# A change to a kernel

A Trainium2 kernel in raw Bass. Each change is traced through the code before it is run; then its result is given, and at the end why.

## The inputs

From the reference program:

~~~python
D_MODEL = 1024
BATCH = 1
SEQ = 256
DEPTH = 1
CHUNK = 64
Q_BLOCK = 128
MEM_LEN = 256
D_MIX = D_MODEL
MLA_HEADS = 8
MLA_NOPE = 64
MLA_ROPE = 32
MLA_V = 64
MLA_WIDTH = MLA_HEADS * MLA_V
Q_LORA = 256
KV_LORA = 128
ROPE_THETA = 10000.0
CONV_CH = D_MIX - MLA_WIDTH
CONV_WIDTH = 31
IN_COLS = Q_LORA + KV_LORA + MLA_ROPE + 2 * CONV_CH
X_HEADS = 4
X_HEAD_DIM = D_MODEL // X_HEADS
N_EXPERTS = 32
TOP_K = 4
D_FF_EXPERT = D_MODEL
SWIGLU_LIMIT = 7.0
SWIGLU_ALPHA = 1.702
MOE_BLOCK = 256
NORM_EPS = 1e-5
MAX_OFFSET = 4096
kernel_name = "hybrid_mla_conformer_memxattn_moe"
_drawn_inputs = setup_inputs
def setup_inputs(seed: int = 0) -> dict:
    key = jax.random.key(seed)
    ks = jax.random.split(key, 32)
    f32 = jnp.float32
    L = DEPTH
    def w(k, shape, fan_in):
        return jax.random.normal(k, shape, f32) * (fan_in ** -0.5)
    def gain(k, shape):
        return 1.0 + 0.02 * jax.random.normal(k, shape, f32)
    def bias(k, shape):
        return 0.01 * jax.random.normal(k, shape, f32)
    x = jax.random.normal(ks[0], (BATCH, SEQ, D_MODEL), f32)
    mem = jax.random.normal(ks[1], (BATCH, MEM_LEN, D_MODEL), f32)
    offs = jax.random.randint(ks[2], (BATCH, 1), 0, MAX_OFFSET, dtype=jnp.int32)
    positions = offs + jnp.arange(SEQ, dtype=jnp.int32)[None, :]
    return {
        "x": x,
        "mem": mem,
        "positions": positions,
        "g_mix": gain(ks[3], (L, D_MODEL)),
        "w_in": w(ks[4], (L, D_MODEL, IN_COLS), D_MODEL),
        "g_q": gain(ks[5], (L, Q_LORA)),
        "w_uq": w(ks[6], (L, Q_LORA, MLA_HEADS * (MLA_NOPE + MLA_ROPE)), Q_LORA),
        "g_kv": gain(ks[7], (L, KV_LORA)),
        "w_ukv": w(ks[8], (L, KV_LORA, MLA_HEADS * (MLA_NOPE + MLA_V)), KV_LORA),
        "w_dw": w(ks[9], (L, CONV_WIDTH, CONV_CH), CONV_WIDTH),
        "b_dw": bias(ks[10], (L, CONV_CH)),
        "g_conv_ln": gain(ks[11], (L, CONV_CH)),
        "b_conv_ln": bias(ks[12], (L, CONV_CH)),
        "w_out": w(ks[13], (L, D_MIX, D_MODEL), D_MIX),
        "g_xattn": gain(ks[14], (L, D_MODEL)),
        "g_mem": gain(ks[15], (L, D_MODEL)),
        "w_xq": w(ks[16], (L, D_MODEL, D_MODEL), D_MODEL),
        "w_xkv": w(ks[17], (L, D_MODEL, 2 * D_MODEL), D_MODEL),
        "w_xo": w(ks[18], (L, D_MODEL, D_MODEL), D_MODEL),
        "g_ffn": gain(ks[19], (L, D_MODEL)),
        "w_router": w(ks[20], (L, D_MODEL, N_EXPERTS), D_MODEL),
        "b_router": bias(ks[21], (L, N_EXPERTS)),
        "w_up": w(ks[22], (L, N_EXPERTS, D_MODEL, 2 * D_FF_EXPERT), D_MODEL),
        "b_up": bias(ks[23], (L, N_EXPERTS, 2 * D_FF_EXPERT)),
        "w_down": w(ks[24], (L, N_EXPERTS, D_FF_EXPERT, D_MODEL), D_FF_EXPERT),
        "b_down": bias(ks[25], (L, N_EXPERTS, D_MODEL)),
        "g_final": gain(ks[26], (D_MODEL,)),
    }
def setup_inputs(seed=0):
    import zlib
    import numpy as np
    out = dict(_drawn_inputs(seed))
    spreads = {}
    factors = {'g_q': 4.188,
     'g_kv': 5.365,
     'b_conv_ln': 20.251,
     'g_xattn': 24.73,
     'b_up': 34.028,
     'b_down': 39.333,
     'g_final': 7.86,
     'b_dw': 8.0,
     'g_conv_ln': 7.451,
     'g_mem': 3.831,
     'g_ffn': 3.937,
     'b_router': 7.729}
    for name, (base, spread) in spreads.items():
        noise = np.random.default_rng([zlib.crc32(name.encode()), seed]).standard_normal(out[name].shape)
        drawn = base * np.exp(spread * noise) if base else spread * noise
        out[name] = __import__('jax').numpy.asarray(drawn.astype(out[name].dtype))
    for name, factor in factors.items():
        out[name] = (out[name] * factor).astype(out[name].dtype)
    return out
~~~

## The kernel

This version passes the check below. Parts that the changes do not touch are left out, as marked.

~~~python
import numpy as np
import concourse.bass as bass
from concourse import mybir
from contextlib import ExitStack
D = 1024
T = 256
M = 256
P = 128
KT = D // P
TT = T // P
CHUNK = 64
HEADS, NOPE, ROPE, VDIM = 8, 64, 32, 64
QK = NOPE + ROPE
Q_LORA, KV_LORA = 256, 128
CONV, TAPS = 512, 31
CT = CONV // P
TOK_COLS = Q_LORA + KV_LORA + ROPE
IN_COLS = TOK_COLS + 2 * CONV
XH, XD = 4, 256
E, TOPK, FF = 32, 4, 1024
CAP = 64
# ... lines 22 to 25 left out
GROUP = 2
UPS, DOWNS = 8 // GROUP, 4 // GROUP
RING, LOADS, CYCLE = 20 // GROUP, 12 // GROUP, 5
ABSENT = 4096.0
SLAB = 2 * D
NVEC = 15 + 4 * KT
BANK = 512
def trunk_jobs():
    jobs = [("u0", "a", "a"), ("rx", "v", "v"), ("u1", "v", "v"), ("cv0", "a", "v")]
# ... lines 35 to 40 left out
    jobs += [("cv3", "a", "v")]
    jobs += [(f"s0{i}", "v", "v") for i in range(2)]
    jobs += [(f"s1{i}", "v", "v") for i in range(4)]
# ... lines 44 to 52 stand in the diff
    jobs += [(f"xq{i}", "a", "a") for i in range(4)]
    jobs += [(f"xs{t}{g}", "v", "v") for t in range(2) for g in range(2)]
    jobs += [("xv3", "a", "a")]
    jobs += [(f"xp{t}{g}", "a", "a") for t in range(2) for g in range(2)]
# ... lines 57 to 67 stand in the diff
    fp32, i32, u32 = mybir.dt.float32, mybir.dt.int32, mybir.dt.uint32
# ... lines 69 to 72 left out
    with ctx:
        def sb(name, cols, dt=fp32):
            return ctx.enter_context(nc.sbuf_tensor(name, [P, cols], dt))
        def sem(name):
            return ctx.enter_context(nc.semaphore(name))
        ring = sb("ring", 20 * SLAB)
        def slab(i, n=1):
            return ring[:, i * SLAB:(i + n) * SLAB]
# ... lines 81 to 88 left out
        low, end = carve(KT * IN_COLS, [
# ... lines 90 to 92 left out
        high, end = carve(8 * SLAB, [
# ... lines 94 to 98 left out
        def part(name):
            base, n = low[name] if name in low else high[name]
            return ring[:, base:base + n]
# ... lines 102 to 110 left out
        q_tok = part("qtok").rearrange("p (a h n) -> p a h n", a=TT, h=HEADS)
        KTs = part("KT").rearrange("p (h t) -> p h t", h=HEADS)
        qTs = part("qT").rearrange("p (h t) -> p h t", h=HEADS)
# ... lines 114 to 124 stand in the diff
        sq4 = part("qtok")[:, 0:CT * T].rearrange("p (c t) -> p c t", c=CT)
        rstd_t = part("u")[:, 0:T]
        qT2 = slab(12).rearrange("p (k t) -> p k t", k=KT)
# ... lines 128 to 134 left out
        buf_x = sb("buf_x", TT * D)
# ... lines 136 to 139 left out
        xs = buf_x[:, :].rearrange("p (a n) -> p a n", a=TT)
        hT = buf_f[:, :].rearrange("p (k t) -> p k t", k=KT)
        yT = hT
        h2T = hT
        tT = hT
# ... lines 145 to 148 left out
        rows = buf_k[:, :].rearrange("p (a k q) -> p a k q", a=TT, k=KT)
        xT = buf_v[:, :].rearrange("p (k t) -> p k t", k=KT)
# ... lines 151 to 156 left out
        ident = sb("ident", P)
        ones = sb("ones", P)
        mean_w = sb("mean_w", P)
        before = sb("before", P)
        slot_row = sb("slot_row", P)
# ... lines 162 to 164 left out
        wr_sb = sb("wr_sb", KT * E)
        br_sb = sb("br_sb", E)
        bup_sb = sb("bup_sb", E * 2 * KT)
        channel_vecs = sb("channel_vecs", TAPS * CT + NVEC)
        taps = channel_vecs[:, 0:TAPS * CT]
        vecs = channel_vecs[:, TAPS * CT:]
        gmix_sb, gm_sb, gx_sb, gf_sb = (vecs[:, 15 + i * KT:15 + (i + 1) * KT] for i in range(4))
        small = sb("small", 72)
        stat, roots, newton, scrap = small[:, 0:48], small[:, 48:62], small[:, 62:64], small[:, 64:68]
# ... lines 174 to 178 left out
        meta_i = sb("meta_i", 2 * E, i32)
        cols = buf_v[:, D + 260:D + 264]
        gates2 = buf_m[:, 512:512 + TT * P].rearrange("p (a s) -> p a s", a=TT)
        passed = buf_v[:, D + 800:D + 804]
# ... lines 183 to 189 stand in the diff
        G_sb = buf_v[:, D + 288:D + 800]
        wr3 = wr_sb[:, :].rearrange("p (k e) -> p k e", k=KT)
        tab4 = table[:, :].rearrange("p (e c) -> p e c", c=4)
# ... lines 193 to 199 stand in the diff
        xg = buf_m[:, 0:512].rearrange("p (k s) -> p k s", k=KT)
# ... lines 201 to 204 left out
        low_banks = [ctx.enter_context(nc.psum_tensor(f"bank{i}", [P, BANK], fp32)) for i in range(4)]
        acc2 = [ctx.enter_context(nc.psum_tensor(f"total{t}", [P, D], fp32)) for t in range(TT)]
        banks = [b[:, :] for b in low_banks] + [acc2[t][:, n * BANK:(n + 1) * BANK] for t in range(TT) for n in range(2)]
# ... lines 208 to 212 left out
        for name, first, last in JOBS:
# ... lines 214 to 217 left out
        def bank_of(job):
            return banks[bank_no[job_at[job]]]
        def wait_full(eng, job):
            eng.wait_ge(full[full_at[job][0]], full_at[job][1])
        def wait_drained(eng, job):
            eng.wait_ge(drained[drained_at[job][0]], drained_at[job][1])
        names = ["x0", "x1", "mem", "memT", "pos", "by_channel", "xT0", "xT1", "xT2", "xT3", "wu0", "wu1", "wu2", "wu3",
                 "wc0", "wc1", "wc2", "wc3", "uq", "ukv", "wk0", "wk1", "wv", "wout", "wxq0", "wxq1", "wxo", "bdown", "router", "bup", "late"]
        loaded = {n: sem(f"loaded_{n}") for n in names}
        const_ready = sem("const_ready")
# ... lines 228 to 248 left out
        gate_sig = sem("conv_gate_sigmoid_ready")
# ... lines 250 to 255 stand in the diff
        yconv_ready = sem("conv_output_ready")
# ... lines 257 to 259 left out
        px_ready = sem("cross_probs_ready")
# ... lines 261 to 266 stand in the diff
        gates_ready = sem("gates_ready")
        table_ready = sem("ranks_and_gates_in_table")
        group_in = [sem(f"slabs{i * GROUP}_to_{i * GROUP + GROUP - 1}_in") for i in range(RING)]
        p2_ready = sem("onehot_for_gather_ready")
        p2b_ready = sem("onehot_for_combine_ready")
        pt_full = sem("transposed_onehot_full")
        pt_copied = sem("transposed_onehot_copied")
        g_full = sem("gathered_rows_full")
        g_copied = sem("gathered_rows_copied")
        x_full = sem("gathered_columns_full")
        xg_ready = sem("gathered_columns_ready")
        up_steps = sem("up_slabs_used")
# ... lines 279 to 301 left out
        down_v = w_down
        def slot_of(at):
            return at % RING
        def group(slot):
            return slab(slot * GROUP, GROUP)
        WIDE = GROUP * SLAB
        def krowsq(i):
# ... lines 309 to 319 stand in the diff
            sp.dma_start(channel_vecs[:, :], by_channel).then_inc(loaded["by_channel"], 16)
# ... lines 321 to 323 left out
            for t in range(TT):
                sp.dma_start(xs[:, t, :], x[0, t * P:(t + 1) * P, :]).then_inc(loaded[f"x{t}"], 16)
# ... lines 326 to 349 left out
            def load_up(e, at, i):
                slot = slot_of(at + i)
                sp.dma_start(group(slot), up_v[e, :, i * WIDE:(i + 1) * WIDE]).then_inc(group_in[slot], 16)
# ... lines 353 to 359 stand in the diff
            wait_drained(sp, "w11")
# ... lines 361 to 372 left out
            for h in range(2):
                sp.dma_start(y_sb[h * 64:h * 64 + E, :], b_down[0, :, h * BANK:(h + 1) * BANK]).then_inc(loaded["bdown"], 16)
            load_up(1, LOADS, 2)
            load_up(1, LOADS, 3)
            sp.dma_start(gfin, g_final.rearrange("(a n) -> a n", a=1).broadcast_to([P, D])).then_inc(loaded["late"], 16)
            wait_drained(sp, "meta")
            def last_block(e):
                extra = sp.value_load(meta_i[0:1, bass.ds(e, 1)], min_val=0, max_val=T // CAP - 1)
# ... lines 381 to 389 stand in the diff
                    n2 = last_block(e - 2)
                    for i in range(DOWNS):
                        sp.wait_ge(up_steps, n2 * UPS + (DOWNS + i + 1))
                        load_up(e, j * LOADS, i)
                    for i in range(DOWNS, UPS):
                        sp.wait_ge(down_steps, n2 * DOWNS + (i - DOWNS + 1))
                        load_up(e, j * LOADS, i)
                    n1 = last_block(e - 1)
                    for i in range(DOWNS):
                        sp.wait_ge(up_steps, n1 * UPS + (i + 1))
# ... lines 400 to 405 left out
        def _(pool):
            g = nc.gpsimd
            steps = [0]
            def done(ins):
                steps[0] += 1
                ins.then_inc(const_ready, 1)
                pool.wait_ge(const_ready, steps[0])
            done(g.memset(eps[:, :], EPS))
# ... lines 414 to 423 stand in the diff
                                 base=0, pattern=[[1, E]], channel_multiplier=-1))
            done(g.tensor_copy(sel32[0:E, 0:E], ident[0:E, 0:E]))
# ... lines 426 to 462 left out
            with pool.Fori(0, E) as e:
                extra = pool.value_load(meta_i[0:1, bass.ds(e, 1)], min_val=0, max_val=T // CAP - 1)
                first = pool.value_load(meta_i[0:1, bass.ds(e + E, 1)], min_val=0, max_val=E + T * TOPK // CAP)
# ... lines 466 to 482 left out
        def _(act):
# ... lines 484 to 489 left out
            def root(dst, src, n):
# ... lines 491 to 496 stand in the diff
                act.wait_ge(loaded[f"x{i}"], 16)
                a.activation(part("qT")[:, i * D:(i + 1) * D], xs[:, i, :], ACT.Square,
                             accum_out=stat[:, i:i + 1]).then_inc(x_squares, 1)
# ... lines 500 to 536 left out
            def value_job(i):
                job = f"xv{i}"
                n, t = divmod(i, 2)
                wait_full(act, job)
                drain(job, a.activation(vm[:, n, t * BANK:(t + 1) * BANK], bank_of(job)[:, :], ACT.Copy))
# ... lines 542 to 562 left out
            for i in range(4):
                job = f"qT{i}"
                wait_full(act, job)
                drain(job, a.activation(qTs[0:QK, 2 * i:2 * i + 2, :].rearrange("p h t -> p (h t)"),
# ... lines 567 to 569 left out
            a.activation(part("S0"), part("S0"), ACT.Exp, scale=float(QK) ** -0.5).then_inc(e_ready, 1)
            act.wait_ge(s_ready, 2)
            a.activation(part("S1"), part("S1"), ACT.Exp, scale=float(QK) ** -0.5).then_inc(e_ready, 1)
            for i in range(4):
                key_job(i)
# ... lines 575 to 588 stand in the diff
            wait_full(act, "var")
            root(rstd_t, bank_of("var")[:, 0:T], 1)
# ... lines 591 to 594 left out
            for t in range(TT):
                wait_drained(act, f"w{t}1")
                a.activation(slab(13)[:, t * D:(t + 1) * D], xs[:, t, :], ACT.Square,
                             accum_out=stat[:, 8 + t:9 + t]).then_inc(x1_squares, 1)
# ... lines 599 to 617 left out
            for i in range(4):
                job = f"xo{i}"
                wait_full(act, job)
                drain(job, a.activation(oT2[:, 2 * i:2 * i + 2, :].rearrange("p k t -> p (k t)"),
# ... lines 622 to 624 left out
            a.activation(rows[:, 0].rearrange("p k q -> p (k q)"), xs[:, 0, :], ACT.Square,
                         accum_out=stat[:, 10:11]).then_inc(x2_squares, 1)
            act.wait_ge(x2_squares, 1)
            root(roots[:, 10:11], stat[:, 10:11], D)
            for n in range(2):
# ... lines 630 to 646 stand in the diff
            wait_drained(act, "meta")
# ... lines 648 to 662 stand in the diff
                with act.Fori(0, act.snap(extra + 1)) as r:
                    b = act.snap(first + r)
                    a.activation(scrap[:, 3:4], eps[:, 0:1], ACT.Sigmoid)
                    act.wait_ge(up_steps, b * UPS + UPS)
                    a.activation(U_sb[:, 0:BANK], banks[0], ACT.Copy).then_inc(u_by_a, 1)
                    act.wait_ge(glu_ready, b * 2 + 1)
                    a.activation(sig[:, 0:4, :], A_sb[:, 0:4, 0, :], ACT.Sigmoid, scale=ALPHA).then_inc(sig_ready, 1)
                    act.wait_ge(pt_full, b + 2)
                    a.activation(PT2[:, :], banks[0][:, 0:T], ACT.Copy)
                    a.activation(gslot, banks[0][:, T:T + 1], ACT.Copy).then_inc(pt_copied, 1)
# ... lines 673 to 679 stand in the diff
            a.activation(scrap[:, 1:2], eps[:, 0:1], ACT.Sqrt)
            for t in range(TT):
                act.wait_ge(total_ready, t + 1)
                a.activation(buf_f[:, t * D:(t + 1) * D], acc2[t][:, :], ACT.Square,
                             accum_out=stat[:, 12 + t:13 + t]).then_inc(fin_squares, 1)
# ... lines 685 to 687 left out
        def _(dve):
# ... lines 689 to 708 left out
            def free(job, ins):
                ins.then_inc(drained["v"], 1)
            def bc(ap, n):
                return ap.unsqueeze(2).broadcast_to([ap.shape[0], ap.shape[1], n])
            def gained(i):
                dve.wait_ge(loaded[f"xT{i}"], 16)
                v.tensor_tensor(hT[:, 2 * i:2 * i + 2, :], xT[:, 2 * i:2 * i + 2, :], bc(gmix_sb[:, 2 * i:2 * i + 2], T),
                                ALU.mult).then_inc(h_ready, 1)
            def on_diagonal(dst, c):
                for t in range(TT):
                    v.tensor_scalar(dst[:, t, :], ident[:, :], stat[:, c + t:c + t + 1], None, ALU.mult).then_inc(diag_ready, 1)
            dve.wait_ge(loaded["by_channel"], 16)
# ... lines 721 to 727 stand in the diff
                link(v.tensor_scalar(ang[:, t, :], freq, pos_f[:, t:t + 1], None, ALU.mult))
# ... lines 729 to 828 left out
            mx, sm = stat[:, 24:32], stat[:, 32:48]
            for t, S, keys, per in ((0, S0, P, 4), (1, S1, T, 2)):
# ... lines 831 to 836 left out
                wait_drained(dve, f"s{t}{HEADS // per - 1}")
                link(v.tensor_reduce(mx, S, AX.X, ALU.max))
                v.tensor_tensor(S, S, bc(mx, keys), ALU.subtract).then_inc(s_ready, 1)
            for t, S in ((0, S0), (1, S1)):
# ... lines 841 to 856 stand in the diff
            wait_drained(dve, "mean")
# ... lines 858 to 968 left out
            free("rank", v.scalar_tensor_tensor(pos_v, bank_of("rank")[:, 0:2 * E].rearrange("p (a e) -> p a e", a=TT),
                                                ABSENT, pick, ALU.add, ALU.mult))
            wait_full(dve, "count")
            free("count", v.tensor_tensor(over[0:E, :], limits[0:E, :],
                                          bank_of("count")[0:E, 0:1].broadcast_to([E, T // CAP - 1]), ALU.is_lt))
# ... lines 974 to 977 left out
            free("meta", v.tensor_tensor(meta_i[0:1, :], bank_of("meta")[0:1, 0:2 * E], e_base[0:1, :], ALU.add))
# ... lines 979 to 983 left out
            for t in range(TT):
                v.tensor_tensor(hit[t], hit[t], bc(top4[:, t, :], E), ALU.mult).then_inc(top_ready, 1)
# ... lines 986 to 988 left out
            v.tensor_copy(gate_v, gate).then_inc(table_ready, 1)
# ... lines 990 to 995 stand in the diff
                for t in range(TT):
                    v.tensor_scalar(P2v[:, t, :], slot_row[:, :], cols[:, t:t + 1], None, ALU.is_equal).then_inc(p2_ready, 1)
            def onehot_for_combine(b):
# ... lines 999 to 1005 stand in the diff
                extra = dve.value_load(meta_i[0:1, bass.ds(e, 1)], min_val=0, max_val=T // CAP - 1)
                first = dve.value_load(meta_i[0:1, bass.ds(e + E, 1)], min_val=0, max_val=E + T * TOPK // CAP)
                v.tensor_copy(bcol, bup_sb[:, bass.ds(e * (2 * KT), 2 * KT)]).then_inc(bcol_ready, 1)
                with dve.Fori(0, dve.snap(extra + 1)) as r:
# ... lines 1010 to 1012 left out
                    dve.wait_ge(up_steps, b * UPS + UPS)
                    v.tensor_copy(U_sb[:, BANK:2 * BANK], banks[1]).then_inc(u_by_v, 1)
                    dve.wait_ge(bcol_ready, e + 1)
                    for i in range(2):
# ... lines 1017 to 1026 left out
                        dve.wait_ge(lin_ready, b * 2 + (i + 1))
                        v.scalar_tensor_tensor(lin, lin, 1.0, glu, ALU.add, ALU.mult).then_inc(prod_ready, 1)
# ... lines 1029 to 1034 stand in the diff
                v.scalar_tensor_tensor(out_sb[:, t, :], acc2[t][:, :], stat[:, 12 + t:13 + t], gfin, ALU.mult,
                                       ALU.mult).then_inc(fin_ready, 1)
        @block.tensor
        def _(pe):
            t_ = nc.tensor
            def begin(job):
                i = job_at[job]
                same = [j for j in range(i) if bank_no[j] == bank_no[i]]
                if same:
                    wait_drained(pe, JOBS[same[-1]][0])
# ... lines 1045 to 1051 stand in the diff
                    pe.wait_ge(diag_ready, TT)
                    end("rx", t_.matmul(begin("rx")[:, 0:T], ones[:, :], part("PT1")[:, 0:T], start=True, stop=True))
# ... lines 1054 to 1072 left out
            def key_job(i):
                b = begin(f"xk{i}")
                for j in range(2):
                    for k in range(KT):
                        pe.wait_ge(loaded[f"wk{k // 4}"], 16)
                        at = (2 * i + j) * P
# ... lines 1079 to 1081 left out
            def value_job(i):
                b = begin(f"xv{i}")
                a, n = divmod(i, 2)
                pe.wait_ge(loaded["wv"], 16)
                for k in range(KT):
                    ins = t_.matmul(b[:, :], mT[:, k, a * P:(a + 1) * P], wv_sb[:, k, n * BANK:(n + 1) * BANK],
                                    start=k == 0, stop=k == KT - 1)
                end(f"xv{i}", ins)
# ... lines 1090 to 1146 left out
            for i in range(4):
# ... lines 1148 to 1151 left out
                end(f"s1{i}", ins)
# ... lines 1153 to 1190 stand in the diff
                    t_.matmul(wb[t, n][:, :], yT[:, k, t * P:(t + 1) * P], wout_sb[:, k, n * BANK:(n + 1) * BANK],
# ... lines 1192 to 1196 left out
            pe.wait_ge(const_ready, N_CONST)
# ... lines 1198 to 1217 left out
            def residual_transposes(jobs, t):
                for i in range(2):
                    b = begin(f"{jobs}{t}{i}")
                    for k in range(4):
                        at = (4 * i + k) * P
# ... lines 1223 to 1228 left out
            for i in range(4):
                b = begin(f"xq{i}")
                for j in range(2):
                    for k in range(KT):
                        wait_drained(pe, f"h2T1{k // 4}")
                        pe.wait_ge(loaded[f"wxq{k // 4}"], 16)
                        at = (2 * i + j) * P
# ... lines 1236 to 1279 left out
            def columns(t, i):
                wait_drained(pe, f"wo{t}{i}")
                b = begin(f"tT{t}{i}")
                for k in range(4):
                    at = (4 * i + k) * P
                    ins = t_.transpose(b[:, k * P:(k + 1) * P], xs[:, t, at:at + P], ident[:, :])
                end(f"tT{t}{i}", ins)
            def logits(t):
                b = begin(f"lg{t}")
                for k in range(KT):
# ... lines 1290 to 1298 stand in the diff
            columns(0, 0)
# ... lines 1300 to 1302 left out
            columns(1, 0)
# ... lines 1304 to 1315 stand in the diff
            b = begin("rank")
# ... lines 1317 to 1322 left out
            b = begin("meta")
            wait_drained(pe, "count")
# ... lines 1325 to 1332 stand in the diff
                    for h in range(2):
                        ins = t_.matmul(banks[bank][h * 64:(h + 1) * 64, :], P2v[:, a, h * 64:(h + 1) * 64],
                                        rows[:, a, 4 * h:4 * h + 4, :], start=a == 0, stop=a == 1)
                ins.then_inc(g_full, 1)
            def gather_columns(b, bank):
# ... lines 1338 to 1340 left out
                ins.then_inc(x_full, 1)
            def combine(last=False):
                for a in range(TT):
                    for h in range(2):
                        ins = t_.matmul(banks[4 + 2 * a + h], PT2[h * 64:(h + 1) * 64, a * P:(a + 1) * P],
# ... lines 1346 to 1361 stand in the diff
            def up_slabs(n, turn, j):
                for k in range(KT):
                    i, part = divmod(k, GROUP)
                    at = j * LOADS + i
                    if part == 0:
                        wait_loaded(turn, at)
                    w = group(slot_of(at))[:, part * SLAB:(part + 1) * SLAB]
                    for c in range(2):
                        for h in range(2):
                            ins = t_.matmul(banks[c][h * 64:(h + 1) * 64, :], xg[:, k, :],
                                            w[:, h * FF + c * BANK:h * FF + (c + 1) * BANK],
# ... lines 1373 to 1384 stand in the diff
                                        group(slot_of(at))[:, part * D + h * BANK:part * D + (h + 1) * BANK],
# ... lines 1386 to 1394 stand in the diff
                    up_slabs(n, turn, j)
                    pe.wait_ge(y_ready, n + 1)
                    pe.wait_ge(pt_copied, n + 1)
                    combine()
                    pe.wait_ge(u_by_a, n + 1)
                    for f in range(4):
                        ins = t_.transpose(banks[2][:, f * P:(f + 1) * P], U_sb[:, f * P:(f + 1) * P], ident[:, :])
                    ins.then_inc(t_full, 1)
                    pe.wait_ge(u_by_v, n + 1)
                    for f in range(4, KT):
                        ins = t_.transpose(banks[3][:, (f - 4) * P:(f - 3) * P], U_sb[:, f * P:(f + 1) * P], ident[:, :])
# ... lines 1406 to 1425 stand in the diff
            pe.wait_ge(y_ready, blocks + 1)
            pe.wait_ge(pt_copied, blocks + 1)
# ... lines 1428 to 1458 left out
~~~

## The check

Each version is built for the chip and then run in the instruction-level simulator with its race detector on. The run must end, and the outputs must be finite and agree with the reference within bounds. A version can fail by a data race, a semaphore race, a deadlock, NaN or inf, wrong values, a read of memory that it has not written, or a refusal by the build. The simulator fills memory that was never written with NaN and refuses most reads of bytes that still belong to an earlier tile. The race detector takes semaphore waits and drains, with what follows from them, as order. Queue order serves between TensorE's matmuls and transposes, except in the row-tile case below; on another engine it does not order a compute instruction's write after an earlier compute instruction's read, whatever the distance. It also counts as data races, when nothing orders them, two engines on one PSUM bank and 32-partition quadrant, reads included; two matmuls from different row tiles of one tiling mode into one bank and quadrant; and two Pool instructions in which different Q7 cores both read or both write the same 16 partitions, the cores being counted from each operand's start partition. A wait on an engine's compute instruction covers its earlier compute instructions. Most reads of SBUF or PSUM bytes last written under another tensor's name are refused, padding included.

## Change 1, to the kernel above

~~~diff
--- before.py
+++ after.py
@@ -44,9 +44,8 @@
     jobs += [(f"xk{i}", "a", "a") for i in range(4)]
     jobs += [(f"pT0{i}", "a", "a") for i in range(2)]
     jobs += [(f"pT1{i}", "a", "a") for i in range(4)]
-    jobs += [(f"o{t}", "v", "v") for t in range(2)]
     jobs += [("xv0", "a", "a")]
-    jobs += [(f"oT{t}", "v", "v") for t in range(2)]
+    jobs += [(f"oT{k}", "a", "a") for k in range(4)]
     jobs += [("mean", "v", "v"), ("var", "a", "v"), ("xv1", "a", "a"), ("xv2", "a", "a")]
     jobs += [(f"w{t}{n}", "v", "v") for t in range(2) for n in range(2)]
     jobs += [("h2T00", "v", "v"), ("h2T01", "v", "v"), ("h2T10", "v", "v"), ("h2T11", "v", "v")]
@@ -57,11 +56,10 @@
     jobs += [(f"xo{i}", "a", "a") for i in range(4)]
     jobs += [("wo00", "v", "v"), ("wo01", "v", "v"), ("wo10", "v", "v"), ("tT00", "v", "v"), ("tT01", "v", "v")]
     jobs += [("lg0", "v", "v"), ("tT10", "v", "v"), ("wo11", "v", "v"), ("tT11", "v", "v"), ("lg1", "v", "v")]
-    jobs += [(f"rw{t}{n}", "a", "a") for t in range(2) for n in range(2)]
     jobs += [("rank", "v", "v"), ("count", "v", "v"), ("meta", "v", "v"), ("gT", "a", "a")]
     return jobs
 TAIL_BANKS = {"wo00": 0, "wo01": 1, "wo10": 2, "wo11": 3, "tT00": 4, "tT01": 5, "lg0": 6, "tT10": 0, "tT11": 1,
-              "lg1": 2, "rw00": 4, "rw01": 5, "rw10": 6, "rw11": 7, "rank": 3, "count": 0, "meta": 1, "gT": 0}
+              "lg1": 2, "rank": 3, "count": 0, "meta": 1, "gT": 2}
 def build_program(nc, x, mem, positions, g_mix, w_in, g_q, w_uq, g_kv, w_ukv, w_dw, b_dw, g_conv_ln,
                   b_conv_ln, w_out, g_xattn, g_mem, w_xq, w_xkv, w_xo, g_ffn, w_router, b_router,
                   w_up, b_up, w_down, b_down, g_final, x_t, mem_t, by_channel, out):
@@ -114,11 +112,10 @@
         Vs = part("V").rearrange("p (a n) -> p a n", a=TT)
         S0 = part("S0").rearrange("p (h k) -> p h k", h=HEADS)
         S1 = part("S1").rearrange("p (h k) -> p h k", h=HEADS)
-        PT0 = part("PT0").rearrange("p (h q) -> p h q", h=HEADS)
-        PT1 = part("PT1").rearrange("p (h a q) -> p h a q", h=HEADS, a=TT)
+        PT_early = part("PT1").rearrange("p (h q) -> p h q", h=HEADS)
+        PT_late = part("PT0").rearrange("p (h q) -> p h q", h=HEADS)
         z = part("z").rearrange("p (c t) -> p c t", c=CT)
         acc = part("acc").rearrange("p (c t) -> p c t", c=CT)
-        o_tok = part("S0").rearrange("p (a n) -> p a n", a=TT)
         rtmp = part("S1")[:, 0:4 * HEADS * 16].rearrange("p (i h j) -> p i h j", i=4, h=HEADS)
         ktmp = part("S1")[:, 512:512 + 4 * TT * 16].rearrange("p (i a j) -> p i a j", i=4, a=TT)
         ttmp = part("S0")[:, 0:8 * TT * 16].rearrange("p (i a j) -> p i a j", i=8, a=TT)
@@ -183,7 +180,6 @@
         cap_row = buf_v[:, D + 804:D + 808]
         bcol = buf_v[:, D + 264:D + 280]
         P2 = buf_v[:, D:D + TT * P]
-        P2b = buf_x[:, 0:TT * P]
         PT2 = wr_sb
         gslot = buf_v[:, D + 256:D + 257]
         gcol = buf_v[:, D + 258:D + 260]
@@ -193,7 +189,7 @@
         bup4 = bup_sb[:, :].rearrange("p (e h j) -> p e h j", e=E, h=2)
         bcol2 = bcol.rearrange("p (h j) -> p h j", h=2)
         P2v = P2.rearrange("p (a s) -> p a s", a=TT)
-        P2bv = P2b.rearrange("p (a s) -> p a s", a=TT)
+        P2bv = [mean_w[:, 0:P], channel_vecs[:, 0:P]]
         out_sb = buf_x[:, :].rearrange("p (a n) -> p a n", a=TT)
         U_sb = buf_f[:, 0:1024]
         A_sb = buf_f[:, 1024:2048].rearrange("p (j h t) -> p j h t", j=KT, h=2)
@@ -250,6 +246,7 @@
         q_ready = sem("rotated_q_ready")
         s_ready = sem("mla_scores_ready")
         e_ready = sem("mla_exp_ready")
+        p_ready = sem("mla_probabilities_ready")
         zsq_ready = sem("conv_squares_ready")
         ln_ready = sem("conv_layernorm_ready")
         lnsig_ready = sem("conv_swish_sigmoid_ready")
@@ -261,6 +258,9 @@
         x2_squares = sem("x2_squares_summed")
         x2_scale = sem("x2_scale_ready")
         half_ready = sem("x2_half_mean_ready")
+        rows_ready = sem("expert_rows_ready")
+        first_slab = sem("first_slab_of_first_expert_used")
+        head_in = sem("first_slab_of_second_down_in")
         top_ready = sem("top_values_ready")
         topexp_ready = sem("top_exp_ready")
         picks_ready = sem("picks_ready")
@@ -309,11 +309,9 @@
             return part("PT0")[:, i * T:(i + 1) * T]
         @block.sync
         def _(sp):
-            xt_v = x_t.rearrange("p (k t) -> p k t", k=KT)
             wu_v = w_in[:, 0:KT * TOK_COLS].rearrange("p (k n) -> p k n", k=KT)
             wc_v = w_in[:, KT * TOK_COLS:].rearrange("p (c k n) -> p c k n", c=CT, k=KT)
             def load_pair(i):
-                sp.dma_start(xT[:, 2 * i:2 * i + 2, :], xt_v[:, 2 * i:2 * i + 2, :]).then_inc(loaded[f"xT{i}"], 16)
                 sp.dma_start(wu_sb[:, 2 * i:2 * i + 2, :], wu_v[:, 2 * i:2 * i + 2, :]).then_inc(loaded[f"wu{i}"], 16)
             def load_conv(c):
                 sp.dma_start(wc_sb[:, c], wc_v[:, c]).then_inc(loaded[f"wc{c}"], 16)
@@ -353,7 +351,7 @@
             def load_down(e, at, i):
                 slot = slot_of(at + UPS + i)
                 sp.dma_start(group(slot), down_v[e, :, i * WIDE:(i + 1) * WIDE]).then_inc(group_in[slot], 16)
-            wait_drained(sp, "oT1")
+            wait_drained(sp, "oT3")
             sp.wait_ge(yconv_ready, 1)
             for i in range(DOWNS):
                 load_down(0, 0, i)
@@ -381,9 +379,13 @@
                 first = sp.value_load(meta_i[0:1, bass.ds(e + E, 1)], min_val=0, max_val=E + T * TOPK // CAP)
                 return sp.snap(first + extra)
             n1 = last_block(0)
-            for i in range(DOWNS):
-                sp.wait_ge(up_steps, n1 * UPS + (i + 1))
-                load_down(1, LOADS, i)
+            head = slot_of(LOADS + UPS)
+            sp.wait_ge(first_slab, n1 + 1)
+            sp.dma_start(slab(head * GROUP), down_v[1, :, 0:SLAB]).then_inc(head_in, 16)
+            sp.wait_ge(up_steps, n1 * UPS + 1)
+            sp.dma_start(slab(head * GROUP + 1), down_v[1, :, SLAB:2 * SLAB]).then_inc(group_in[head], 16)
+            sp.wait_ge(up_steps, n1 * UPS + 2)
+            load_down(1, LOADS, 1)
             with sp.Fori(0, (E - 2) // CYCLE) as turn:
                 for j in range(2, 2 + CYCLE):
                     e = turn * CYCLE + j
@@ -414,10 +416,10 @@
             done(g.memset(ident[:, :], 0.0))
             done(g.affine_select(out=ident[:, :], in_=ident[:, :], compare_op=ALU.not_equal, fill=1.0,
                                  base=0, pattern=[[-1, P]], channel_multiplier=1))
+            done(g.memset(ones[:, :], 1.0))
+            done(g.memset(mean_w[:, :], 1.0 / CONV))
             for j in range(16):
                 done(g.memset(freq[:, j:j + 1], float(np.float32(ROPE_THETA) ** np.float32(-2.0 * j / ROPE))))
-            done(g.memset(ones[:, :], 1.0))
-            done(g.memset(mean_w[:, :], 1.0 / CONV))
             done(g.affine_select(out=before[:, :], in_=ones[:, :], compare_op=ALU.is_gt, fill=0.0,
                                  base=0, pattern=[[1, P]], channel_multiplier=-1))
             done(g.affine_select(out=sel32[0:E, E:2 * E], in_=ones[0:E, 0:E], compare_op=ALU.is_gt, fill=0.0,
@@ -491,6 +493,9 @@
                 a.activation(dst, src, ACT.Sqrt, bias=eps[:, 0:1], scale=1.0 / n).then_inc(root_ready, 1)
             def drain(job, ins):
                 ins.then_inc(drained["a"], 1)
+            xt_v = x_t.rearrange("p (k t) -> p k t", k=KT)
+            for i in range(4):
+                act.dma_start(xT[:, 2 * i:2 * i + 2, :], xt_v[:, 2 * i:2 * i + 2, :]).then_inc(loaded[f"xT{i}"], 16)
             act.wait_ge(const_ready, 1)
             a.activation(scrap[:, 0:1], eps[:, 0:1], ACT.Sqrt)
             for i in range(TT):
@@ -575,14 +580,19 @@
             for i in range(2):
                 job = f"pT0{i}"
                 wait_full(act, job)
-                drain(job, a.activation(PT0[:, 4 * i:4 * i + 4, :].rearrange("p h q -> p (h q)"),
-                                        bank_of(job)[:, :], ACT.Copy))
+                drain(job, a.activation(PT_early[:, 4 * i:4 * i + 4, 0:P],
+                                        bank_of(job)[:, :].rearrange("p (h q) -> p h q", h=4), ACT.Copy))
             for i in range(4):
                 job = f"pT1{i}"
+                early, g = i < 2, i % 2
+                dst = PT_early[:, 4 * g:4 * g + 4, P:T] if early else PT_late[:, 4 * g:4 * g + 4, :]
                 wait_full(act, job)
-                drain(job, a.activation(PT1[:, 2 * i:2 * i + 2].rearrange("p h a q -> p (h a q)"),
-                                        bank_of(job)[:, :], ACT.Copy))
+                drain(job, a.activation(dst, bank_of(job)[:, :].rearrange("p (h q) -> p h q", h=4), ACT.Copy))
             value_job(0)
+            for k in range(4):
+                job = f"oT{k}"
+                wait_full(act, job)
+                drain(job, a.activation(yT[:, k, :], bank_of(job)[:, 0:T], ACT.Copy))
             wait_drained(act, "mean")
             a.activation(sq4, acc, ACT.Square).then_inc(zsq_ready, 1)
             a.activation(scrap[:, 3:4], eps[:, 0:1], ACT.Sqrt)
@@ -630,17 +640,17 @@
                 wait_drained(act, f"wo1{n}")
                 a.activation(rows[:, 1, 4 * n:4 * n + 4].rearrange("p k q -> p (k q)"), xs[:, 1, n * BANK:(n + 1) * BANK],
                              ACT.Square, accum_out=stat[:, (14, 11)[n]:(15, 12)[n]]).then_inc(x2_squares, 1)
+                if n == 0:
+                    act.wait_ge(x2_scale, 1)
+                    a.activation(rows[:, 0].rearrange("p k q -> p (k q)"), xs[:, 0, :], ACT.Copy,
+                                 scale=stat[:, 10:11]).then_inc(rows_ready, 1)
             act.wait_ge(x2_squares, 3)
             act.wait_ge(half_ready, 1)
             a.activation(roots[:, 11:12], stat[:, 11:12], ACT.Sqrt, bias=stat[:, 15:16], scale=1.0 / D).then_inc(root_ready, 1)
             a.activation(scrap[:, 2:3], eps[:, 0:1], ACT.Exp)
             act.wait_ge(x2_scale, 2)
-            for t in range(TT):
-                for n in range(2):
-                    job = f"rw{t}{n}"
-                    wait_full(act, job)
-                    drain(job, a.activation(rows[:, t, 4 * n:4 * n + 4].rearrange("p k q -> p (k q)"), bank_of(job)[:, :],
-                                            ACT.Copy, scale=stat[:, 10 + t:11 + t]))
+            a.activation(rows[:, 1].rearrange("p k q -> p (k q)"), xs[:, 1, :], ACT.Copy,
+                         scale=stat[:, 11:12]).then_inc(rows_ready, 1)
             act.wait_ge(top_ready, 1)
             a.activation(stat[:, 16:16 + TT * TOPK], stat[:, 16:16 + TT * TOPK], ACT.Exp).then_inc(topexp_ready, 1)
             a.activation(scrap[:, 0:1], eps[:, 0:1], ACT.Copy).then_inc(y_ready, 1)
@@ -648,15 +658,9 @@
             def gathered(b, bank):
                 act.wait_ge(g_full, b + 1)
                 a.activation(G_sb, banks[bank], ACT.Copy).then_inc(g_copied, 1)
-            def gathered_columns(b, bank):
-                act.wait_ge(x_full, b + 1)
-                a.activation(xg.rearrange("p (h c) s -> p c h s", h=2),
-                             banks[bank].rearrange("p (c h s) -> p c h s", c=4, h=2), ACT.Copy).then_inc(xg_ready, 1)
             gathered(0, 2)
-            gathered_columns(0, 3)
             wait_full(act, "gT")
-            a.activation(PT2[:, 0:P], bank_of("gT")[:, 0:P], ACT.Copy).then_inc(pt_copied, 1)
-            drain("gT", a.activation(PT2[:, P:T], bank_of("gT")[:, P:T], ACT.Copy))
+            a.activation(PT2[:, :], bank_of("gT")[:, 0:T], ACT.Copy).then_inc(pt_copied, 1)
             with act.Fori(0, E) as e:
                 extra = act.value_load(meta_i[0:1, bass.ds(e, 1)], min_val=0, max_val=T // CAP - 1)
                 first = act.value_load(meta_i[0:1, bass.ds(e + E, 1)], min_val=0, max_val=E + T * TOPK // CAP)
@@ -673,7 +677,6 @@
                     act.wait_ge(glu_ready, b * 2 + 2)
                     a.activation(sig[:, 4:8, :], A_sb[:, 4:8, 0, :], ACT.Sigmoid, scale=ALPHA).then_inc(sig_ready, 1)
                     gathered(b + 1, 1)
-                    gathered_columns(b + 1, 0)
                     act.wait_ge(down_steps, b * DOWNS + DOWNS)
                     act.wait_ge(pt_copied, b + 2)
                     a.activation(y_sb, banks[2], ACT.Copy, scale=gslot).then_inc(y_ready, 1)
@@ -721,7 +724,7 @@
             gained(0)
             gained(1)
             dve.wait_ge(loaded["pos"], 16)
-            dve.wait_ge(const_ready, 19)
+            dve.wait_ge(const_ready, 21)
             link(v.tensor_copy(pos_f, pos_i))
             ang = ttmp[:, 0]
             for t in range(TT):
@@ -841,16 +844,9 @@
                 dve.wait_ge(e_ready, t + 1)
                 link(v.tensor_reduce(sm[:, 8 * t:8 * t + 8], S, AX.X, ALU.add))
             link(v.reciprocal(sm, sm))
+            for t, S, keys in ((0, S0, P), (1, S1, T)):
+                v.tensor_tensor(S, S, bc(sm[:, 8 * t:8 * t + 8], keys), ALU.mult).then_inc(p_ready, 1)
             conv_taps((2, taps_of[6:]), (3, taps_of))
-            for t in range(TT):
-                wait_full(dve, f"o{t}")
-                free(f"o{t}", v.tensor_tensor(o_tok[:, t, :].rearrange("p (h n) -> p h n", h=HEADS),
-                                              bank_of(f"o{t}")[:, :].rearrange("p (h n) -> p h n", h=HEADS),
-                                              bc(sm[:, 8 * t:8 * t + 8], VDIM), ALU.mult))
-            for t in range(TT):
-                wait_full(dve, f"oT{t}")
-                free(f"oT{t}", v.tensor_copy(yT[:, 0:4, t * P:(t + 1) * P],
-                                             bank_of(f"oT{t}")[:, :].rearrange("p (k q) -> p k q", k=4)))
             dve.wait_ge(conv_step, conv_n[0])
             wait_full(dve, "mean")
             free("mean", v.tensor_tensor(acc, acc, bank_of("mean")[:, 0:T].unsqueeze(1).broadcast_to([P, CT, T]), ALU.subtract))
@@ -990,6 +986,12 @@
             v.tensor_copy(gates2[:, :, 64:64 + E], gate).then_inc(gates_ready, 1)
             wait_drained(dve, "meta")
             dve.wait_ge(loaded["bup"], 16)
+            gain = gf_sb.rearrange("p (h c) -> p c h", h=2).unsqueeze(3).broadcast_to([P, 4, 2, CAP])
+            def gathered_columns(b, bank):
+                dve.wait_ge(x_full, b + 1)
+                v.tensor_tensor(xg.rearrange("p (h c) s -> p c h s", h=2),
+                                banks[bank].rearrange("p (c h s) -> p c h s", c=4, h=2), gain, ALU.mult).then_inc(xg_ready, 1)
+            gathered_columns(0, 3)
             def onehot_for_gather(b):
                 dve.wait_ge(g_full, b)
                 dve.wait_ge(cols_ready, b + 1)
@@ -999,7 +1001,7 @@
                 dve.wait_ge(pt_full, b + 1)
                 dve.wait_ge(cols_ready, b + 1)
                 for t in range(TT):
-                    v.tensor_scalar(P2bv[:, t, :], slot_row[:, :], cols[:, t:t + 1], None, ALU.is_equal).then_inc(p2b_ready, 1)
+                    v.tensor_scalar(P2bv[t], slot_row[:, :], cols[:, t:t + 1], None, ALU.is_equal).then_inc(p2b_ready, 1)
                 v.tensor_copy(gcol, cols[:, 2:4]).then_inc(p2b_ready, 1)
             v.tensor_copy(newton[:, 0:1], eps[:, 0:1]).then_inc(p2b_ready, 1)
             with dve.Fori(0, E) as e:
@@ -1029,6 +1031,7 @@
                         dve.wait_ge(prod_ready, b * 2 + (i + 1))
                         dve.wait_ge(sig_ready, b * 2 + (i + 1))
                         v.tensor_tensor(actT[:, js, :], lin, sig[:, js, :], ALU.mult).then_inc(act_ready, 1)
+                    gathered_columns(b + 1, 0)
             dve.wait_ge(loaded["late"], 16)
             for t in range(TT):
                 rstd(f"out{t}", 12 + t, D, 1)
@@ -1045,7 +1048,7 @@
                 return bank_of(job)
             def end(job, ins):
                 ins.then_inc(full[full_at[job][0]], 1)
-            pe.wait_ge(const_ready, 20)
+            pe.wait_ge(const_ready, 4)
             ub = [begin(f"u{t}") for t in range(TT)]
             for k in range(KT):
                 if k == 6:
@@ -1153,38 +1156,34 @@
             wait_drained(pe, "rm")
             for i in range(4):
                 key_job(i)
-            pe.wait_ge(e_ready, 1)
+            pe.wait_ge(p_ready, 1)
             for i in range(2):
                 b = begin(f"pT0{i}")
                 for h in range(4):
                     ins = t_.transpose(b[:, h * P:(h + 1) * P], S0[:, 4 * i + h, :], ident[:, :])
                 end(f"pT0{i}", ins)
-            pe.wait_ge(e_ready, 2)
+            pe.wait_ge(p_ready, 2)
             for i in range(4):
                 b = begin(f"pT1{i}")
+                a, g = divmod(i, 2)
+                for h in range(4):
+                    ins = t_.transpose(b[:, h * P:(h + 1) * P], S1[:, 4 * g + h, a * P:(a + 1) * P], ident[:, :])
+                end(f"pT1{i}", ins)
+            value_job(0)
+            wait_drained(pe, "pT13")
+            for k in range(4):
+                b = begin(f"oT{k}")
                 for h in range(2):
-                    for a in range(2):
-                        ins = t_.transpose(b[:, (2 * h + a) * P:(2 * h + a + 1) * P],
-                                           S1[:, 2 * i + h, a * P:(a + 1) * P], ident[:, :])
-                end(f"pT1{i}", ins)
-            wait_drained(pe, "pT13")
-            for t in range(TT):
-                b = begin(f"o{t}")
-                for h in range(HEADS):
-                    for a in range(t + 1):
-                        lhs = PT0[:, h, :] if t == 0 else PT1[:, h, a, :]
-                        ins = t_.matmul(b[:, h * VDIM:(h + 1) * VDIM], lhs, Vs[:, a, h * VDIM:(h + 1) * VDIM],
-                                        start=a == 0, stop=a == t)
-                end(f"o{t}", ins)
-            value_job(0)
-            wait_drained(pe, "o1")
-            for t in range(TT):
-                b = begin(f"oT{t}")
-                for k in range(4):
-                    ins = t_.transpose(b[:, k * P:(k + 1) * P], o_tok[:, t, k * P:(k + 1) * P], ident[:, :])
-                end(f"oT{t}", ins)
+                    at = (2 * k + h) * VDIM
+                    t_.matmul(b[h * 64:(h + 1) * 64, 0:T], Vs[:, 0, at:at + VDIM], PT_early[:, 2 * k + h, :],
+                              start=True, stop=False)
+                for h in range(2):
+                    at = (2 * k + h) * VDIM
+                    ins = t_.matmul(b[h * 64:(h + 1) * 64, P:T], Vs[:, 1, at:at + VDIM], PT_late[:, 2 * k + h, :],
+                                    start=False, stop=True)
+                end(f"oT{k}", ins)
             pe.wait_ge(loaded["wout"], 16)
-            wait_drained(pe, "oT1")
+            wait_drained(pe, "oT3")
             wb = {(t, n): begin(f"w{t}{n}") for t in range(TT) for n in range(2)}
             def attention_half(t, n):
                 for k in range(4):
@@ -1290,9 +1289,8 @@
                     wait_drained(pe, f"tT{t}{k // 4}")
                     ins = t_.matmul(b[:, 0:E], tT[:, k, t * P:(t + 1) * P], wr3[:, k, :], start=k == 0, stop=k == KT - 1)
                 end(f"lg{t}", ins)
-            def residual_into_total(t):
-                for n in range(2):
-                    t_.matmul(banks[4 + 2 * t + n], ident[:, :], xs[:, t, n * BANK:(n + 1) * BANK], start=True, stop=False)
+            def residual_into_total(t, n):
+                t_.matmul(banks[4 + 2 * t + n], ident[:, :], xs[:, t, n * BANK:(n + 1) * BANK], start=True, stop=False)
             output_job(0, 0, range(KT))
             output_job(0, 1, range(KT))
             output_job(1, 0, range(KT))
@@ -1304,12 +1302,8 @@
             output_job(1, 1, range(4, KT), half)
             columns(1, 1)
             logits(1)
-            for t in range(TT):
-                for n in range(2):
-                    b = begin(f"rw{t}{n}")
-                    for k in range(4):
-                        ins = t_.transpose(b[:, k * P:(k + 1) * P], tT[:, 4 * n + k, t * P:(t + 1) * P], ident[:, :])
-                    end(f"rw{t}{n}", ins)
+            for n in range(2):
+                residual_into_total(0, n)
             pick = rt[:, 64:128].rearrange("p (a e) -> p a e", a=TT)
             over = rt[:, 178:178 + T // CAP - 1]
             pe.wait_ge(picks_ready, 2)
@@ -1325,8 +1319,6 @@
             for j in range(T // CAP - 1):
                 ins = t_.matmul(b[0:1, 0:2 * E], over[0:E, j:j + 1], sel32[0:E, :], start=j == 0, stop=j == T // CAP - 2)
             end("meta", ins)
-            wait_drained(pe, "rw01")
-            residual_into_total(0)
             def gather(b, bank):
                 pe.wait_ge(p2_ready, b * 2 + 2)
                 for a in range(TT):
@@ -1346,16 +1338,21 @@
                                         y_sb[h * 64:(h + 1) * 64, :], start=False, stop=last)
                     if last:
                         ins.then_inc(total_ready, 1)
-            wait_drained(pe, "rw11")
+            def rounds_of(e):
+                extra = pe.value_load(meta_i[0:1, bass.ds(e, 1)], min_val=0, max_val=T // CAP - 1)
+                first = pe.value_load(meta_i[0:1, bass.ds(e + E, 1)], min_val=0, max_val=E + T * TOPK // CAP)
+                return extra, first
+            pe.wait_ge(rows_ready, TT)
             gather(0, 2)
-            residual_into_total(1)
+            wait_drained(pe, "meta")
+            head = rounds_of(0)
+            residual_into_total(1, 0)
             gather_columns(0, 3)
+            residual_into_total(1, 1)
             b = begin("gT")
             pe.wait_ge(gates_ready, 1)
             t_.transpose(b[:, 0:P], gates2[:, 0, :], ident[:, :]).then_inc(pt_full, 1)
             end("gT", t_.transpose(b[:, P:T], gates2[:, 1, :], ident[:, :]))
-            wait_drained(pe, "meta")
-            wait_drained(pe, "gT")
             pe.wait_ge(loaded["bdown"], 32)
             def wait_loaded(turn, at):
                 pe.wait_ge(group_in[slot_of(at)], turn * (CYCLE * LOADS // RING * 16) + (at // RING + 1) * 16)
@@ -1373,12 +1370,16 @@
                                             start=k == 0, stop=k == KT - 1)
                     if part == GROUP - 1:
                         ins.then_inc(up_steps, 1)
+                    elif k == 0 and j == 0:
+                        ins.then_inc(first_slab, 1)
             def down_slabs(n, turn, j, half):
                 pe.wait_ge(act_ready, n * 2 + (half + 1))
                 for f in range(4 * half, 4 * half + 4):
                     i, part = divmod(f, 2 * GROUP)
                     at = j * LOADS + UPS + i
                     if part == 0:
+                        if i == 0 and j == 1:
+                            pe.wait_ge(head_in, 16)
                         wait_loaded(turn, at)
                     for h in range(2):
                         ins = t_.matmul(banks[2][h * 64:(h + 1) * 64, :], actT[:, f, :],
@@ -1386,9 +1387,8 @@
                                         start=f == 0, stop=f == KT - 1)
                     if part == 2 * GROUP - 1:
                         ins.then_inc(down_steps, 1)
-            def expert(e, turn, j):
-                extra = pe.value_load(meta_i[0:1, bass.ds(e, 1)], min_val=0, max_val=T // CAP - 1)
-                first = pe.value_load(meta_i[0:1, bass.ds(e + E, 1)], min_val=0, max_val=E + T * TOPK // CAP)
+            def expert(e, turn, j, rounds=None):
+                extra, first = rounds or rounds_of(e)
                 with pe.Fori(0, pe.snap(extra + 1)) as r:
                     n = pe.snap(first + r)
                     pe.wait_ge(xg_ready, n + 1)
@@ -1406,20 +1406,20 @@
                     ins.then_inc(t_full, 1)
                     pe.wait_ge(p2b_ready, n * 3 + 4)
                     for a in range(TT):
-                        t_.transpose(banks[0][:, a * P:(a + 1) * P], P2bv[:, a, :], ident[:, :])
+                        t_.transpose(banks[0][:, a * P:(a + 1) * P], P2bv[a], ident[:, :])
                     for a in range(TT):
-                        ins = t_.matmul(banks[0][:, T:T + 1], P2bv[:, a, :], gcol[:, a:a + 1], start=a == 0, stop=a == 1)
+                        ins = t_.matmul(banks[0][:, T:T + 1], P2bv[a], gcol[:, a:a + 1], start=a == 0, stop=a == 1)
                     ins.then_inc(pt_full, 1)
                     gather(n + 1, 1)
                     down_slabs(n, turn, j, 0)
                     pe.wait_ge(pt_copied, n + 2)
                     gather_columns(n + 1, 0)
                     down_slabs(n, turn, j, 1)
-            with pe.Fori(0, E // CYCLE) as turn:
-                for j in range(CYCLE):
+            expert(0, 0, 0, head)
+            expert(1, 0, 1)
+            with pe.Fori(0, (E - 2) // CYCLE) as turn:
+                for j in range(2, 2 + CYCLE):
                     expert(turn * CYCLE + j, turn, j)
-            for e in range(E - E % CYCLE, E):
-                expert(e, E // CYCLE, e % CYCLE)
             last_b = pe.value_load(meta_i[0:1, 2 * E - 1:2 * E], min_val=0, max_val=E + T * TOPK // CAP)
             last_r = pe.value_load(meta_i[0:1, E - 1:E], min_val=0, max_val=T // CAP - 1)
             blocks = pe.snap(last_b + last_r + 1)
~~~

### Trace

1. Hunks in order.
- Jobs: `o0`, `o1`, `oT0`, `oT1` become `oT0..oT3`, drained by ScalarE; `rw*` goes; `gT` moves to bank 2.
- `PT_early` [P,8,256] lies over `PT1` and `PT_late` [P,8,128] over `PT0`; `o_tok` goes.
- `P2bv` moves from `buf_x` to `mean_w` and `channel_vecs[:, 0:P]`.
- New semaphores: `p_ready`, `rows_ready`, `first_slab`, `head_in`.
- SP: `x_t` loads go to the ScalarE queue, one wait names `oT3`, and the first down group of expert 1 is split.
- Pool: `ones` and `mean_w` come before `freq`.
- ScalarE: new drains; `rows` copied from `xs`; `gathered_columns` removed; one `gT` copy.
- VectorE: const wait 21, normalised S, no `o`/`oT` work, `gathered_columns` with `gf`.
- TensorE: const wait 4, new attention, `residual_into_total(t, n)`, early `rounds_of(0)`, experts 0 and 1 peeled.

2. Job numbering. The old list had `o0,o1,xv0,oT0,oT1`, five jobs; the new has `xv0,oT0..oT3`, also five, so later positions do not shift before the tail. ScalarE drains pT0, pT1, `value_job(0)`, oT0..3; TensorE issues the same order. Counting back eight from `oT0` gives `xk3`, drained earlier in that order, so a rotation over eight banks makes no cycle. The allocation lines themselves are left out.

3. Constants. Counts are eps 1, ident 2 and 3, `ones` 4, `mean_w` 5, `freq` 6 to 21. VectorE needs `freq`: `const_ready, 21`. TensorE needs `ident` and `ones`: 4. Is `mean_w` covered for the mean matmul? VectorE passed 21 before the attention work, and TensorE waits on its `p_ready`, so 5 is implied.

4. Attention layout. `pT0{i}` puts S0 heads 4i..4i+3 into `PT_early[..., 0:P]`. For i=0,1 `a=0`, keys 0..127 of the late queries go to `PT_early[..., P:T]`; for i=2,3 `a=1` goes to `PT_late`. ScalarE's `early, g = i < 2, i % 2` agrees. The `oT{k}` output on partitions h*64.. is head 2k+h, channel 128k+64h+n, which is `yT[:, k, :]`.

5. Do the accumulation bits hold? The h=0 matmul with `start=True` clears quadrants 0 and 1 and writes columns 0:256; h=1 does quadrants 2 and 3. The `start=False` matmuls add to P:T on set bits. The Trainium skill's PSUM page states clearing per bank and quadrant, so h=1's start leaves h=0 alone. Both halves use all 128 rows, hence no row-tile conflict. On the chip `last_mm` has no effect, so columns 0:128 ending without it read properly there.

6. Normalisation. `link` on the reductions and on `reciprocal` precedes the multiplies by `sm`; S was written by the exps behind `e_ready`. TensorE waits for `p_ready` 1 and 2 instead of the exps. Overwriting `PT1`, once read by the "rx" matmul, follows `wait_full(act, "pT00")`, later on TensorE's in-order queue.

7. Removed waits on VectorE: full `o0,o1,oT0,oT1`. The next such wait, full `mean`, comes from TensorE work that the job list places after `oT3`. SP's `wait_drained(sp, "oT3")` covers TensorE's reads of PT and V, and `yconv_ready` covers VectorE. Whether a left-out line still names `oT1` cannot be seen; `o1` no longer exists and could not be named.

8. Rows. `rows[:, 0]` is overwritten by its own engine: Square first, then Copy. `act.wait_ge(x2_squares, 1)` stands between them. For `rows[:, 1]`, `x2_squares, 3` does the same. The scales are guarded by `x2_scale` 1 and 2. ScalarE's new wait on `x2_scale, 1` needs the root it already issued; VectorE's lines there are left out, but the printed `half_ready` work needs only the n=0 square, already issued. The gain `gf` leaves rows and returns in `gathered_columns`, so values are kept.

9. Gain shape. The bank is (c h s), `xg` block k=4h+c, and `gf_sb` read as "p (h c) -> p c h" gives column 4h+c. Out steps are 64, 256, 1; gain steps 1, 4, 0: three free dims each, matching the skill's mention of three 3-D patterns for `s3s3d3_tt`. Only one input is PSUM, both start at partition 0, and fp32 goes to SBUF.

10. Loop order for `xg`. In trip 0 VectorE ends with `x_full` ≥ 2, which TensorE raises after `up_slabs(0)`, so overwriting `xg` is safe; then `xg_ready` 2 opens `up_slabs(1)` on bank 0. ScalarE's PT2 read of bank 0 is closed by `pt_copied, n + 2` before `gather_columns`. Does bank 1 stay protected now that ScalarE no longer gives `xg_ready`? `gather_columns` must read `G_sb`; its waits (lines 1338 to 1340) are left out and untouched. `G_sb` rewriting waits on the next `g_full`, behind the earlier columns on TensorE. The last trip gathers one unused block as before.

11. Could VectorE block at `gathered_columns(0, 3)`? It needs gather(0), hence `p2_ready` 2. No call making it is printed between this point and the loop; the maker of block 0's onehot is in left-out lines. `meta`, `gates_ready` and `top_ready` are all issued before it, and ScalarE's path to `gathered(0, 2)` waits only on these. A first onehot inside the loop would stall here, but `gather(n + 1, 1)` in trip n calls for the loop to make block b+1.

12. `P2bv`. `channel_vecs` has 124+47 columns; `gf_sb` starts at 124+15+24=163, beyond 128. Columns 124..127 and the taps are early vectors. The first write waits `pt_full, 1`, after all TensorE mean work and, transitively, the conv. Later trips wait `pt_full, b + 1`.

13. Bank 2 and the tail. gather(0,2) → ScalarE copy → columns → `gT` in bank 2. Loop transposes into bank 2 follow `pt_copied, n + 1`, which the whole copy of `gT` raises; thus the dropped drained increment has no waiter. Banks 4 and 5: `logits(0)` waited for tT00 and tT01. Bank 6: lg0 is drained before `meta`. Bank 7 lost its `begin`: its last pre-tail job is `xo0`, drained before the `wo` outputs that needed it.

14. Ring. LOADS=6, RING=10; expert 1's down group is at 10, slot 0. `first_slab` rises only for j==0, k==0, now only expert 0, reaching n1+1. Slab 0 loads then; slab 1 after `up_steps` n1*4+1. TensorE waits `head_in` 16 and `group_in[0]` 32 at j==1, i==0. Peeled experts 0 and 1 plus 6 turns of j=2..6 give 32. At turn 1, j=2 (e=7): at 12, slot 2, wait 48+32=80, and true load 42 is the fifth in slot 2, 80. At e=31, turn 5, j=6 agrees likewise.

15. Early `rounds_of(0)` stands after `wait_drained(pe, "meta")`; the tuple is truthy. No fault found. The riskiest new access is VectorE's `gathered_columns`, writing `xg` and reading bank 0, closed by `dve.wait_ge(x_full, b + 1)` and `pe.wait_ge(xg_ready, n + 1)`. The forecast is a pass, with left-out lines the remaining risk.

Verdict before the run: it passes the check (chance of passing: 82 in 100).

### Result

The version passed the check. It also gave the right result on a Trainium2 chip.

## Why change 1 passed

A near version failed with a data race:

~~~text
RaceCondition: Single-core race (core 0)
READ(wr_sb) without proper synchronization with prior op WRITE(wr_sb) which is Activation instruction #94, but this READ is only synchronized with Activation instructions through #93.
Prior Instruction I-1186 : ACT Activation out=[dt.float32@wr_sb_set+128:[[256, 128], [1, 128]]] in=[dt.float32@bank2_set+128:[[512, 128], [1, 128]], 0, 1, 0] func=ActivationFunctionType.Copy  update:S[psum_drained_by_scalar]++1
[cut]
~~~

From that version to this one:

~~~diff
--- before.py
+++ after.py
@@ -661,6 +661,5 @@
             gathered(0, 2)
             wait_full(act, "gT")
-            a.activation(PT2[:, 0:P], bank_of("gT")[:, 0:P], ACT.Copy).then_inc(pt_copied, 1)
-            drain("gT", a.activation(PT2[:, P:T], bank_of("gT")[:, P:T], ACT.Copy))
+            a.activation(PT2[:, :], bank_of("gT")[:, 0:T], ACT.Copy).then_inc(pt_copied, 1)
             with act.Fori(0, E) as e:
                 extra = act.value_load(meta_i[0:1, bass.ds(e, 1)], min_val=0, max_val=T // CAP - 1)
~~~

`combine()` reads all of `PT2` (which is `wr_sb`): the slices `a * P:(a + 1) * P` for `a` 0 and 1. For block 0 its guard is `pe.wait_ge(pt_copied, n + 1)`, so the value 1. The change also removes `wait_drained(pe, "gT")`, so that guard alone must cover both halves. It does, because one copy, `a.activation(PT2[:, :], bank_of("gT")[:, 0:T], ACT.Copy).then_inc(pt_copied, 1)`, writes both.

In the near version the first-half copy raised `pt_copied`, and the second half, `PT2[:, P:T]`, raised only the drained count. The message's write fits: `wr_sb_set+128`, 128 columns, from `bank2_set+128`, updating `psum_drained_by_scalar`. Its reader was synchronized only through Activation #93, one short of #94. The message does not name that reader; it is likely `combine()` at `a` 1. In the kernel before the change the same two copies were safe because TensorE also waited with `wait_drained(pe, "gT")`.

The deciding rule is the check's: a wait on an engine's compute instruction covers its earlier compute instructions, and so not a later one. The PSUM page agrees in substance: engine-attached updates fire on that instruction's completion. The near version on the chip: not run.

The trace in hindsight. The forecast was right. Step 13 decided it: `pt_copied, n + 1` is raised by "the whole copy of `gT`", and the dropped drained increment has no waiter. It applied this to bank 2, not to `combine()` reading `PT2`, and step 15 named another access as riskiest.

Step 8 is false in "the printed `half_ready` work needs only the n=0 square": the printed lines hold only the semaphore and `act.wait_ge(half_ready, 1)`; its producer is left out. Step 11 is false in "ScalarE's path to `gathered(0, 2)` waits only on these": the printed path also waits on `half_ready`, `x2_scale` and, inside `gathered`, `g_full`, and `gates_ready` is waited on by TensorE.

Steps 2 (bank rotation), 10 (waits in `gather_columns`), 11 (who makes block 0's onehot) and 13 (bank 7's last job) rested on unseen lines or a guess. The simulator pass settles the doubts of steps 10 and 11 for the simulator; the chip's right result shows no stall there.

To carry over. When a change removes a wait on one semaphore, list every read and write that it covered and check that the waits and drains still there cover all of them: an increment on the last of them, or on a later compute instruction of the same engine, does so, and one on an earlier part of a split copy does not.
